# A change to a kernel

A Trainium2 kernel in Tile. Each change is traced through the code before it is run; then its result is given, and at the end why.

## The inputs

From the reference program:

~~~python
D_MODEL = 1024
BATCH = 1
SEQ = 256
DEPTH = 2
MLA_HEADS = 8
MLA_Q_LORA = 256
MLA_KV_LORA = 128
MLA_NOPE = 64
MLA_ROPE = 32
MLA_V = 64
MLA_WIDTH = MLA_HEADS * MLA_V
DIFF_HEADS = 4
DIFF_HEAD_DIM = 64
DIFF_WIDTH = DIFF_HEADS * 2 * DIFF_HEAD_DIM
DIFF_ROT = DIFF_HEAD_DIM // 4
ROPE_THETA = 500000.0
Q_BLOCK = 128
DEEPNORM_ALPHA = (2 * DEPTH) ** 0.25
DEEPNORM_BETA = (8 * DEPTH) ** -0.25
LN_EPS = 1e-5
RMS_EPS = 1e-6
IN_SPLITS = (MLA_Q_LORA, MLA_KV_LORA, MLA_ROPE, MLA_WIDTH,
             DIFF_WIDTH, DIFF_WIDTH, DIFF_WIDTH, DIFF_WIDTH, 2 * D_MODEL)
IN_COLS = sum(IN_SPLITS)
GRID_W = 64
CTX_LEN = 256
N_MIXERS = 2
N_HEADS = 16
N_KV_HEADS = 4
HEAD_DIM = 64
GROUP = N_HEADS // N_KV_HEADS
Q_WIDTH = N_HEADS * HEAD_DIM
KV_WIDTH = N_KV_HEADS * HEAD_DIM
WINDOW = 128
BLOCK = 128
SPAN = BLOCK + 2 * WINDOW
ROPE_BASE = 10000.0
AXIS_DIM = HEAD_DIM // 2
FOURIER_GROUPS = 4
FOURIER_GROUP_CH = D_MODEL // FOURIER_GROUPS
D_FF = 2816
N_MOD = 9
NEG_INF = -1e30
def setup_inputs(seed=0):
    out = dict(first_inputs(seed))
    for name, value in second_inputs(seed + 1).items():
        if name != "x":
            out[name + "_2"] = value
    return out
def setup_inputs(seed=0):
    import zlib
    import numpy as np
    out = dict(_drawn_inputs(seed))
    spreads = {}
    factors = {'g_q': 8.0,
     'w_q_up': 3.138,
     'g_kv': 8.0,
     'w_kv_up': 2.707,
     'diff_lambda': 3.002,
     'g_diff': 8.0,
     'w_branch_a': 2.687,
     'b_merge': 8.0,
     'mod_b_2': 4.091,
     'attn_bqkv_2': 8.0,
     'attn_sink_2': 8.0}
    for name, (base, spread) in spreads.items():
        noise = np.random.default_rng([zlib.crc32(name.encode()), seed]).standard_normal(out[name].shape)
        drawn = base * np.exp(spread * noise) if base else spread * noise
        out[name] = __import__('jax').numpy.asarray(drawn.astype(out[name].dtype))
    for name, factor in factors.items():
        out[name] = (out[name] * factor).astype(out[name].dtype)
    return out
~~~

## The kernel

This version passes the check below. Parts that the changes do not touch are left out, as marked.

~~~python
import math
from contextlib import ExitStack
import numpy as np
import concourse.bass as bass
import concourse.tile as tile
from concourse import mybir
from concourse._compat import with_exitstack
from concourse.masks import make_identity
F32 = mybir.dt.float32
F32R = mybir.dt.float32r
BF16 = mybir.dt.bfloat16
AF = mybir.ActivationFunctionType
ALU = mybir.AluOpType
AX = mybir.AxisListType
D, S, DEPTH = 1024, 256, 2
KD = D // 128
D_FF = 2816
KF = D_FF // 128
ALPHA = (2.0 * DEPTH) ** 0.25
MLA_SCALE = 1.0 / math.sqrt(96)
LAM_INIT = [0.8 - 0.6 * math.exp(-0.3 * l) for l in range(DEPTH)]
PAIRS = [((2 * g) * 4 + i, (2 * g + 1) * 4 + i) for g in range(2) for i in range(4)]
COL = {}
def _col(name, n):
    COL[name] = (sum(w for _, w in COL.values()), n)
for _l in range(DEPTH):
    _col(f"g_q{_l}", 2)
    _col(f"g_kv{_l}", 1)
    _col(f"g_diff{_l}", 1)
    _col(f"b_merge{_l}", 16)
# ... lines 31 to 39 left out
NC = sum(w for _, w in COL.values())
NHL = 4
NRAW = 5
class Net:
    def __init__(self, ctx, tc, d, stop=None):
        self.ctx, self.tc, self.nc, self.d, self.stop = ctx, tc, tc.nc, d, stop
        pool = lambda name, **k: ctx.enter_context(tc.tile_pool(name=name, **k))
        self.const = pool("const", bufs=1)
        self.wp = pool("wp", bufs=1)
        self.big = pool("big", bufs=1)
        self.tmp = pool("tmp", bufs=1)
        self.ps = pool("ps", bufs=1, space=bass.MemoryType.PSUM)
# ... lines 52 to 57 left out
    def A(self, shape, dtype, name):
        return self.big.tile(shape, dtype, tag="A", bufs=15, name=name)
    def t1(self, shape=(128, 256), dtype=F32, name="t1"):
        return self.tmp.tile(list(shape), dtype, tag="t1", bufs=6, name=name)
    def t2(self, shape=(128, 512), dtype=F32, name="t2"):
        return self.tmp.tile(list(shape), dtype, tag="t2", bufs=4, name=name)
    def small(self, n, name="sm"):
        return self.tmp.tile([128, n], F32, tag="sm", bufs=12, name=name, padded_shape=[128, 8])
    def mm(self, shape, name="mmps"):
        return self.ps.tile(shape, F32, tag="mm", bufs=4, name=name)
    def tr(self, shape, name="trps"):
        return self.ps.tile(shape, F32, tag="tr", bufs=2, name=name)
    def o(self, shape, name="ops"):
        return self.ps.tile(shape, F32, tag="o", bufs=2, name=name)
    def col(self, name, j=0, n=1):
        o, w = COL[name]
        return self.cols[:, o + j:o + j + n]
    def piece(self, src, parts=1, ahead=False):
        nc, n = self.nc, src.shape[-1]
        raw = self.wp.tile([128, 1024], F32, tag="raw", bufs=NRAW, name="raw")
# ... lines 78 to 80 left out
        else:
            hi = self.wp.tile([128, 1024], F32R, tag="hi", bufs=NHL, name="hi")
            lo = self.wp.tile([128, 1024], F32R, tag="lo", bufs=NHL, name="lo")
        for i in range(parts):
            c = slice(i * n // parts, (i + 1) * n // parts)
            nc.sync.dma_start(out=raw[:, c], in_=src[:, c])
            nc.scalar.activation(hi[:, c], raw[:, c], AF.Copy)
            nc.vector.tensor_tensor(lo[:, c], raw[:, c], hi[:, c], op=ALU.subtract)
        self.bg()
        return hi, lo
    def after(self, i):
        return self.tc.issue_after(i.ins)
    def mm3(self, out, w, x, start, stop):
        (wh, wl), (xh, xl) = w, x
        mm = self.nc.tensor.matmul
        mm(out, wh, xh, start=start, stop=False)
        mm(out, wh, xl, start=False, stop=False)
        self.last_mm = mm(out, wl, xh, start=False, stop=stop)
    def split(self, hi, lo, src, lo_eng=None):
        self.nc.scalar.activation(hi, src, AF.Copy)
        (lo_eng or self.nc.vector).tensor_tensor(lo, src, hi, op=ALU.subtract)
    def bg(self):
        self.bg_acc += self.bg_rate
        while self.bg_acc >= 1.0:
            self.bg_acc -= 1.0
            self.bg_step()
    def bg_step(self):
        while self.bgq:
            try:
                next(self.bgq[0])
                return
            except StopIteration:
                self.bgq.pop(0)
    def bg_until(self, key):
        while key not in self.mods_done:
            self.bg_step()
    def mod_task(self, l, r, half, vecs):
        nc = self.nc
        accs = [self.tmp.tile([128, 512], F32, tag="acc", bufs=2, name="acc") for _ in vecs]
        for kc in range(4):
            raw = self.wp.tile([128, 1024], F32, tag="raw", bufs=NRAW, name="mraw")
            nc.sync.dma_start(out=raw, in_=self.d["mod_w"][l, r, half, kc])
            for k2 in range(2):
                k = 2 * kc + k2
                w = raw[:, k2 * 512:(k2 + 1) * 512]
                for v, acc in zip(vecs, accs):
                    s = self.silu_c[:, v * KD + k:v * KD + k + 1]
                    if k == 0:
                        nc.vector.tensor_scalar(acc, w, s, None, op0=ALU.mult)
                    else:
                        nc.vector.scalar_tensor_tensor(acc, w, s, acc, op0=ALU.mult, op1=ALU.add)
            if kc < 3:
                yield
        pend = []
        for v, acc in zip(vecs, accs):
            parts = []
            for i in range(3):
                p = self.tmp.tile([128, 512], BF16, tag="modp", bufs=3, name="modp")
                if i < 2:
                    nc.scalar.activation(p, acc, AF.Copy)
                if i == 0:
                    nc.vector.tensor_tensor(acc, acc, p, op=ALU.subtract)
                elif i == 2:
                    nc.vector.tensor_tensor(p, acc, parts[1], op=ALU.subtract)
                parts.append(p)
            yield
            ps = self.tr([128, 4], name="modps")
            for jb in range(4):
                for i, p in enumerate(parts):
                    nc.tensor.matmul(ps[:, jb:jb + 1], p[:, jb * 128:(jb + 1) * 128], self.ones_bf,
                                     start=(i == 0), stop=(i == 2))
            c0 = r * KD + half * 4
            nc.vector.tensor_tensor(self.mod[l, v][:, c0:c0 + 4], ps, self.col(f"modb{l}", c0, 4), op=ALU.add)
        if half == 1:
            self.mods_done.add((l, r))
        yield
    def modcol(self, l, v, r, j=0, n=KD):
        return self.mod[l, v][:, r * KD + j:r * KD + j + n]
    def ln_new(self, zc, early=None):
        st = dict(zc=zc, early=early)
        for nm in ("C", "S1", "S2"):
            st[nm] = self.tmp.tile([128, 256], F32, tag="lnp", bufs=6, name="ln" + nm)
        return st
    def ln_block(self, st, j, ps, ax, gate):
        nc, zc = self.nc, st["zc"]
        if j == 1:
            with self.after(self.last_mm):
                cs = self.col_sums([[st["z0"]]], 1.0 / 128)
                cb = self.tr([128, 256], name="c_bc")
                self.bcast(cb, cs)
            nc.scalar.activation(st["C"], cb, AF.Copy)
            nc.vector.tensor_tensor(zc[:, 0], st["z0"], st["C"], op=ALU.subtract)
            nc.scalar.activation(st["S2"], zc[:, 0], AF.Square)
            nc.gpsimd.tensor_copy(st["S1"], zc[:, 0])
            if st.get("early"):
                self.early_block(st["early"], 0, zc[:, 0])
        comb = (lambda out, a: nc.vector.scalar_tensor_tensor(out, ps, gate, a, op0=ALU.mult, op1=ALU.add)) \
            if gate is not None else (lambda out, a: nc.vector.tensor_tensor(out, ps, a, op=ALU.add))
        z = zc[:, j]
        if j == 0:
            z0 = self.t1(name="z0")
            comb(z0, ax)
            st["z0"] = z0
            return
        else:
            axc = self.t1(name="axc")
            nc.gpsimd.tensor_tensor(axc, ax, st["C"], op=ALU.subtract)
            comb(z, axc)
        if st.get("early"):
            self.early_block(st["early"], j, z)
        if j == KD - 1:
            sq = self.t1(name="sq")
            nc.scalar.activation(sq, z, AF.Square)
            st["sq"] = sq
        else:
            sq = self.t1(name="sq")
            nc.scalar.activation(sq, z, AF.Square)
            nc.gpsimd.tensor_tensor(st["S1"], st["S1"], z, op=ALU.add)
            nc.gpsimd.tensor_tensor(st["S2"], st["S2"], sq, op=ALU.add)
    def col_sums(self, rows, scale):
        nc, n = self.nc, len(rows)
        sp = self.tr([n, 256], name="sum_ps")
        flat = [(i, t, j == 0 and i == 0, j == len(r) - 1 and i == n - 1) for i, r in enumerate(rows) for j, t in enumerate(r)]
        for i, t, first, last in flat:
            nc.tensor.matmul(sp, self.sel[:, 2 * i:2 * i + 2][:, :n] if n == 2 else self.sel[:, 0:1], t,
                             start=first, stop=last)
        sb = self.t1((128, 256), name="sum_sb")
        nc.scalar.activation(sb[0:n], sp, AF.Copy, scale=scale)
        tp = self.tr([128, 2, n], name="sum_tp")
        for t in range(2):
            nc.tensor.transpose(tp[:, t], sb[0:n, t * 128:(t + 1) * 128], self.ident[0:n, 0:n])
        sm = self.small(2 * n)
        nc.vector.tensor_copy(sm.rearrange("p (s t) -> p t s", s=n), tp)
        return sm
    def bcast(self, ps, cols):
        for t in range(2):
            self.nc.tensor.transpose(ps[:, t * 128:(t + 1) * 128],
                                     cols[:, t:t + 1].to_broadcast([128, 128]), self.ident)
    def rstd(self, out, mean_sq, eps, n):
        nc = self.nc
        v = self.small(n, "v")
        nc.vector.tensor_scalar(v, mean_sq, 1.0, eps, op0=ALU.mult, op1=ALU.add)
        nc.gpsimd.tensor_tensor(out, v, self.neg_half[:, :n], op=ALU.pow)
    def ln_stats(self, st):
        nc, zc = self.nc, st["zc"]
        sm = self.col_sums([[st["S1"], zc[:, KD - 1]], [st["S2"], st["sq"]]], 1.0 / D)
        db = self.tr([128, 256], name="d_bc")
        self.bcast(db, sm[:, 0:2])
        nd, r = [self.tmp.tile([128, 256], F32, tag="lnp", bufs=6, name=nm) for nm in ("lnD", "lnR")]
        nc.scalar.activation(nd, db, AF.Copy, scale=-1.0)
        m2 = self.small(2)
        nc.vector.tensor_tensor(m2, sm[:, 0:2], sm[:, 0:2], op=ALU.mult)
        var = self.small(2)
        nc.vector.tensor_tensor(var, sm[:, 2:4], m2, op=ALU.subtract)
        rs = self.small(2)
        self.rstd(rs, var, 1e-5, 2)
        rb = self.tr([128, 256], name="r_bc")
        self.bcast(rb, rs)
        nc.scalar.activation(r, rb, AF.Copy)
        st["nd"], st["r"] = nd, r
    def ln_apply(self, st, js, outs):
        nc, zc = self.nc, st["zc"]
        for j in js:
            nc.vector.tensor_tensor(zc[:, j], zc[:, j], st["nd"], op=ALU.add)
            nc.vector.tensor_tensor(zc[:, j], zc[:, j], st["r"], op=ALU.mult)
            outs(j, zc[:, j])
    def ln_finish(self, st, outs):
        self.ln_stats(st)
        self.ln_apply(st, range(KD), outs)
    def affine_hl(self, hi, lo, n, a, b):
        nc = self.nc
        nc.scalar.activation(hi, n, AF.Identity, scale=a, bias=b)
        h = self.t1(name="h32")
        nc.scalar.activation(h, n, AF.Identity, scale=a, bias=b)
        nc.vector.tensor_tensor(lo, h, hi, op=ALU.subtract)
    def early_new(self, ab):
        nc = self.nc
        ts = [self.A([128, 2, 3, 258], F32R, "early") for _ in range(3)]
        abk = ab.rearrange("p (i k) -> p k i", i=2)
        for q, t in enumerate(ts):
            n = 3 if q < 2 else 2
            src = abk[:, 3 * q:3 * q + n]
            nc.scalar.activation(t[:, 0, :n, 256:258], src, AF.Copy)
            nc.vector.tensor_tensor(t[:, 1, :n, 256:258], src, t[:, 0, :n, 256:258], op=ALU.subtract)
        return dict(ab=ab, g=lambda i, k: ts[k // 3][:, i, k % 3])
    def early_block(self, ea, j, z):
        nc, a = self.nc, ea["ab"][:, j:j + 1]
        hi, lo = ea["g"](0, j)[:, :256], ea["g"](1, j)[:, :256]
        h = self.t1(name="g32")
        nc.scalar.activation(hi, z, AF.Copy, scale=a)
        nc.vector.tensor_scalar(h, z, a, None, op0=ALU.mult)
        nc.vector.tensor_tensor(lo, h, hi, op=ALU.subtract)
    def early_fix(self, st, ps):
        nc, m = self.nc, ps.shape[0]
        w = self.small(2, "aw")[0:m]
        nc.vector.tensor_copy(w, ps[:, 256:258])
        t = self.t1(name="fix")[0:m]
        nc.vector.scalar_tensor_tensor(t, st["nd"][0:m], w[:, 0:1], ps[:, :256], op0=ALU.mult, op1=ALU.add)
        nc.vector.tensor_tensor(t, t, st["r"][0:m], op=ALU.mult)
        return t, w[:, 1:2]
    def mod_affine(self, g, b, l, v, rshift, name):
        nc = self.nc
        ab = self.const.tile([128, 2 * KD], F32, name="ab_" + name)
        nc.vector.scalar_tensor_tensor(ab[:, :KD], self.modcol(l, v, rshift + 1), 1.0, g, op0=ALU.add, op1=ALU.mult)
        nc.vector.scalar_tensor_tensor(ab[:, KD:], self.modcol(l, v, rshift + 1), 1.0, b, op0=ALU.add, op1=ALU.mult)
        nc.vector.tensor_tensor(ab[:, KD:], ab[:, KD:], self.modcol(l, v, rshift), op=ALU.add)
        return ab
    def scaled(self, g, n, s, name):
        t = self.const.tile([128, n], F32, name=name)
        self.nc.vector.tensor_scalar(t, g, s, None, op0=ALU.mult)
        return t
    def setup(self):
        nc, d, const = self.nc, self.d, self.const
        self.cols = const.tile([128, NC], F32, name="cols")
        nc.sync.dma_start(out=self.cols, in_=d["cols"])
        self.tab1 = const.tile([128, 3, 256], F32, tag="tab", name="tab1")
        nc.sync.dma_start(out=self.tab1, in_=d["tab1"])
        self.ident = const.tile([128, 128], F32, name="ident")
        make_identity(nc, self.ident)
        self.ident_bf = const.tile([128, 128], BF16, name="ident_bf")
        nc.vector.tensor_copy(self.ident_bf, self.ident)
        for nm, val, n, dt in (("neg_half", -0.5, 8, F32), ("ones_bf", 1.0, 1, BF16)):
            t = const.tile([128, n], dt, name=nm)
            nc.vector.memset(t, val)
            setattr(self, nm, t)
        self.sel = const.tile([128, 4], F32, name="sel")
        nc.vector.memset(self.sel, 0.0)
        nc.vector.memset(self.sel[:, 0:4:3], 1.0)
        self.nlam = [self.lam(l) for l in range(DEPTH)]
        self.silu_c = const.tile([128, 2 * KD], F32, name="silu_c")
        with self.after(self.lam_exp):
            nc.scalar.activation(self.silu_c, self.col("c", 0, 2 * KD), AF.Silu)
        self.mod = {}
        for l, v in ((0, 0), (0, 1), (1, 0)):
            self.mod[l, v] = const.tile([128, (5 if v else 9) * KD], F32, name=f"mod{l}{v}")
        self.mods_done = set()
        for l in range(2):
            for r in range(9):
                for half in range(2):
                    self.bgq.append(self.mod_task(l, r, half, [0, 1] if l == 0 and r < 5 else [0]))
    def proj_block(self, w, xhl, out):
        wh, wl = w
        m = out.shape[0]
        for k in range(KD):
            self.mm3(out, (wh[:, k * m:(k + 1) * m], wl[:, k * m:(k + 1) * m]), xhl(k), k == 0, k == KD - 1)
    def lam(self, l):
        nc = self.nc
        lp = self.t2((128, 4, 64), name="lp")
        nc.sync.dma_start(out=lp, in_=self.d["lam"][l].partition_broadcast(128))
        pr = self.t1((128, 2, 64), name="lpr")
        nc.vector.tensor_tensor(pr, lp[:, 0:4:2, :], lp[:, 1:4:2, :], op=ALU.mult)
        s = self.small(2, "lams")
        nc.vector.reduce_sum(s, pr, axis=AX.X)
        e = self.small(2, "lame")
        self.lam_exp = nc.scalar.activation(e, s, AF.Exp)
        nl = self.const.tile([128, 1], F32, name=f"neglam{l}")
        nc.vector.scalar_tensor_tensor(nl, e[:, 1:2], -LAM_INIT[l], e[:, 0:1], op0=ALU.add, op1=ALU.subtract)
        return nl
    def rms(self, src_list, sq_list, gcols, scale, eps, name):
        nc = self.nc
        sp = self.col_sums([sq_list], scale)
        r = self.small(2)
        self.rstd(r, sp, eps, 2)
        yield
        rb = self.tr([128, 256], name="rms_bc")
        self.bcast(rb, r)
        outs = []
        for i, src in enumerate(src_list):
            h = self.t1(name="rmsn")
            nc.vector.scalar_tensor_tensor(h, src, gcols[:, i:i + 1], rb, op0=ALU.mult, op1=ALU.mult)
            outs.append(h)
        yield outs
    def block1(self, l, src, ln_next):
# ... lines 354 to 356 left out
        W = d["w_in"][l]
        tab = self.tab1
        cos_m, sin_m = tab[:, 2], tab[:, 2]
        nlam = self.nlam[l]
        gdiff = self.scaled(self.col(f"g_diff{l}"), 1, 1.0 - LAM_INIT[l], f"gdiff{l}")
        self.bg_rate = 0.0
        st = src.get("st")
        raw = []
        if st is None:
            for i in range(4):
                w = src["first"].pop(0) if src["first"] else self.piece(W[i] if i < 3 else d["w_kr"][l])
                ps = self.mm([128, 256])
                self.proj_block(w, xhl, ps[0:64] if i == 3 else ps)
                raw.append((ps, None))
        else:
            self.ln_stats(st)
            ex = lambda k: [st["early"]["g"](i, k) for i in range(2)]
            pss = []
            for i in range(4):
                ps = self.mm([128, 258])
                ps = ps[0:64] if i == 3 else ps
                self.proj_block(st["ahead"][i], ex, ps)
                pss.append(ps)
                if i == 1:
                    self.ln_apply(st, range(0, 3), src["outs"])
                    raw.append(self.early_fix(st, pss[0]))
            self.ln_apply(st, range(3, KD), src["outs"])
            raw += [self.early_fix(st, ps) for ps in pss[1:]]
        def biased(out, i, func=AF.Identity):
            ps, b = raw[i]
            if b is None:
                nc.scalar.activation(out, ps, AF.Copy if func == AF.Identity else func)
            else:
                nc.scalar.activation(out, ps, func, bias=b)
        cq, cqsq = [], []
        for i in range(2):
            t, q = self.t1(name="cq"), self.t1(name="cqsq")
            biased(t, i)
            biased(q, i, AF.Square)
            cq.append(t), cqsq.append(q)
        rms_q = self.rms(cq, cqsq, self.col(f"g_q{l}", 0, 2), 1.0 / 256, 1e-6, "cq")
        next(rms_q)
        cqhl = self.t2((128, 2, 256), F32R, name="cqh"), self.t2((128, 2, 256), F32R, name="cql")
        ckv, ckvsq = self.t1(name="ckv"), self.t1(name="ckvsq")
        biased(ckv, 2)
        biased(ckvsq, 2, AF.Square)
        rms_kv = self.rms([ckv], [ckvsq], self.col(f"g_kv{l}"), 1.0 / 128, 1e-6, "ckv")
        next(rms_kv)
        kvhl = self.t2((128, 2, 256), F32R, name="kvhl")
        kvh, kvl = kvhl[:, 0], kvhl[:, 1]
        def low_rank():
            for i, t in enumerate(next(rms_q)):
                self.split(cqhl[0][:, i], cqhl[1][:, i], t)
            self.split(kvh, kvl, next(rms_kv)[0])
        if st is None:
            krr = raw[3][0]
        else:
            krr = self.t1(name="krr")
            biased(krr[0:64], 3)
        kr, kr2 = self.t1(name="kr"), self.t1(name="kr2")
        nc.vector.tensor_tensor(kr[0:32], krr[0:32], cos_m[0:32], op=ALU.mult)
        nc.vector.tensor_tensor(kr2[0:32], krr[32:64], sin_m[32:64], op=ALU.mult)
        nc.vector.tensor_tensor(kr[0:32], kr[0:32], kr2[0:32], op=ALU.add)
        krh = self.t1(dtype=F32R, name="krh")
        nc.scalar.activation(krh[0:32], kr[0:32], AF.Copy)
        nc.vector.tensor_tensor(kr[0:32], kr[0:32], krh[0:32], op=ALU.subtract)
        ka = [self.A([128, 8, 256], F32R, nm) for nm in ("kah", "kal")]
        self.bg_rate = self.rates["gate"]
        sg = self.A([128, 2, 4, 256], F32, "sg")
        qa = [self.A([128, 8, 256], F32R, nm) for nm in ("qah", "qal")]
        va = [self.A([128, 2, 4, 3, 64], F32R, nm) for nm in ("vah", "val")]
        for v in va:
            nc.gpsimd.memset(v[:, :, :, 1, :].bitcast(F32), 0.0)
        wq, wkv = [], []
        def branch_gate(g, j):
            ps = self.mm([128, 256])
            self.proj_block(self.piece(W[3 + 4 * g + j]), xhl, ps)
            nc.scalar.activation(sg[:, g, j], ps, AF.Silu)
        def q_up(hp, h2):
            if h2 == 0:
                wq.append(self.piece(d["w_q_up"][l, hp]))
            wh, wl = wq[hp]
            ps = self.mm([128, 2, 256])
            for i in range(2):
                hh = h2 * 2 + i
                for k in range(2):
                    cs = slice((k * 4 + hh) * 128, (k * 4 + hh + 1) * 128)
                    self.mm3(ps[:, i], (wh[:, cs], wl[:, cs]), (cqhl[0][:, k], cqhl[1][:, k]), k == 0, k == 1)
            q32, r2 = self.t2((128, 2, 256), name="q32"), self.t2((128, 2, 256), name="q32b")
            nc.scalar.activation(q32[0:64], ps[0:64], AF.Copy)
            both = lambda t: t.rearrange("p (o c) -> p o c", o=1).to_broadcast([32, 2, 256])
            nc.vector.tensor_tensor(q32[64:96], ps[64:96], both(cos_m[64:96]), op=ALU.mult)
            nc.vector.tensor_tensor(r2[64:96], ps[96:128], both(sin_m[96:128]), op=ALU.mult)
            nc.vector.tensor_tensor(q32[64:96], q32[64:96], r2[64:96], op=ALU.add)
            hs = slice(hp * 4 + h2 * 2, hp * 4 + h2 * 2 + 2)
            self.split(qa[0][0:96, hs], qa[1][0:96, hs], q32[0:96])
        def k_up(h2):
            if not wkv:
                wkv.append(self.piece(d["w_kv_up"][l]))
            wh, wl = wkv[0]
            ps = self.mm([128, 2, 256])
            for i in range(2):
                cs = slice((h2 * 2 + i) * 64, (h2 * 2 + i + 1) * 64)
                self.mm3(ps[0:64, i], (wh[:, cs], wl[:, cs]), (kvh, kvl), True, True)
            hs = slice(h2 * 2, h2 * 2 + 2)
            for i, k in enumerate((krh.bitcast(F32), kr)):
                nc.scalar.activation(ka[i][64:96, hs], k[0:32].rearrange("p (o c) -> p o c", o=1).to_broadcast([32, 2, 256]), AF.Copy)
            self.split(ka[0][0:64, hs], ka[1][0:64, hs], ps[0:64])
        def v_up(t):
            wh, wl = wkv[0]
            ps = self.mm([128, 4, 2, 64])
            ts = slice(t * 128, (t + 1) * 128)
            self.mm3(ps, (kvh[:, ts], kvl[:, ts]), (wh[:, 512:], wl[:, 512:]), True, True)
            self.split(va[0][:, t, :, 0:3:2], va[1][:, t, :, 0:3:2], ps)
        for g, j, extra in ((0, 0, []), (0, 1, []), (0, 2, [(q_up, 0, 0)]), (0, 3, [(q_up, 0, 1)]), (1, 0, [(q_up, 1, 0)]),
# ... lines 472 to 476 left out
            for f, *a in extra:
                f(*a)
            if st is not None:
                src["late"](4 * g + j, st["zc"][:, 4 * g + j])
        self.bg_rate = self.rates["rope"]
        shuf = [(i ^ 8) if i < 16 else i for i in range(32)]
        qk = []
        for g in range(2):
            t = self.A([128, 2, 4, 256], F32R, "qkd")
            for j in range(4):
                ps = self.mm([128, 256])
                self.proj_block(self.piece(W[11 + 4 * g + j]), xhl, ps)
                self.rope(t[:, 0, j], t[:, 1, j], ps, tab[:, 0], tab[:, 1], shuf)
            qk.append(t)
        qd, kd = qk
        vd = self.A([128, 2, 2, 512], F32R, "vd")
        for c in range(2):
            pss = [self.mm([128, 256]) for _ in range(2)]
            for kh in range(2):
                wh, wl = self.piece(W[19 + 2 * c + kh])
                for t in range(2):
                    for k4 in range(4):
                        k = kh * 4 + k4
                        ts = slice(t * 128, (t + 1) * 128)
                        cs = slice(k4 * 256, (k4 + 1) * 256)
                        self.mm3(pss[t], (xh[:, k, ts], xl[:, k, ts]), (wh[:, cs], wl[:, cs]), k == 0, k == KD - 1)
            for t in range(2):
                cs = slice(c * 256, (c + 1) * 256)
                self.split(vd[:, 0, t, cs], vd[:, 1, t, cs], pss[t])
        self.bg_rate = self.rates["attn"]
        gt = [self.A([128, 8, 256], F32, f"gate{g}") for g in range(2)]
        gates = list(range(16))
        def gate():
            if gates:
                j = gates.pop(0)
                ps = self.mm([128, 256])
                self.proj_block(self.piece(W[23 + j]), xhl, ps)
                nc.scalar.activation(gt[j // 8][:, j % 8], ps, AF.Identity, bias=self.col(f"b_merge{l}", j))
        yb = self.A([128, 2, 4, 256], F32R, "yb")
        ya_box = []
        def diff_scores(h):
            scs = [self.mm([128, 2, 256], name="sc") for c in range(2)]
            rw = [slice(0, 64), slice(64, 128)]
            for qb in range(2):
                qs = slice(qb * 128, (qb + 1) * 128)
                for i, (a, b) in enumerate(((0, 0), (0, 1), (1, 0))):
                    for c in range(2):
                        nc.tensor.matmul(scs[c][:, qb], qd[rw[c], a, h, qs], kd[rw[c], b, h], start=(i == 0), stop=(i == 2))
            ps, den, rec = [], self.small(4, "den"), self.small(4, "rec")
            for c in range(2):
                nm = self.small(2, "nm")
                nc.vector.reduce_max(nm, scs[c], axis=AX.X, negate=True)
                nc.vector.tensor_scalar(nm, nm, 0.125, None, op0=ALU.mult)
                p = self.t2((128, 2, 256), name="p")
                for qb in range(2):
                    nc.scalar.activation(p[:, qb], scs[c][:, qb], AF.Exp, scale=0.125, bias=nm[:, qb:qb + 1],
                                         accum_out=den[:, 2 * c + qb:2 * c + qb + 1])
                ps.append(p)
            nc.vector.reciprocal(rec, den)
            nc.vector.tensor_scalar(rec[:, 2:4], rec[:, 2:4], nlam, None, op0=ALU.mult)
            for qb in range(2):
                nc.scalar.activation(ps[0][:, qb], ps[0][:, qb], AF.Copy, scale=rec[:, qb:qb + 1])
                nc.vector.scalar_tensor_tensor(ps[0][:, qb], ps[1][:, qb], rec[:, 2 + qb:3 + qb], ps[0][:, qb], op0=ALU.mult, op1=ALU.add)
            return ps[0]
        def transposed(p):
            tp = self.tr([128, 2, 256], name="tp")
            for qb in range(2):
                for kb in range(2):
                    nc.tensor.transpose(tp[:, kb, qb * 128:(qb + 1) * 128], p[:, qb, kb * 128:(kb + 1) * 128], self.ident)
            pth, ptl = self.t2((128, 2, 256), F32R, name="pth"), self.t2((128, 2, 256), F32R, name="ptl")
            self.split(pth, ptl, tp)
            return pth, ptl
        def diff_av(h, pt):
            pth, ptl = pt
            ov = self.o([128, 256])
            for kb in range(2):
                vs = slice(h * 128, (h + 1) * 128)
                self.mm3(ov, (vd[:, 0, kb, vs], vd[:, 1, kb, vs]), (pth[:, kb], ptl[:, kb]), kb == 0, kb == 1)
            sq, os = self.t1(name="osq"), self.t1(name="osg")
            nc.scalar.activation(sq, ov, AF.Square)
            nc.vector.tensor_tensor(os, ov, sg[:, 1, h], op=ALU.mult)
            return os, sq
        def diff_out(h, oo):
            rms = self.rms([oo[0]], [oo[1]], gdiff, 1.0 / 128, 1e-5, "yb")
            def rest():
                self.split(yb[:, 0, h], yb[:, 1, h], next(rms)[0])
            return (lambda: next(rms)), rest
        mla = {}
        def mla_scores(hd):
            if hd % 2 == 0:
                mla["den"] = self.small(4, "den")
            den, e = mla["den"], hd % 2
            sc = self.mm([128, 2, 256], name="sc")
            for qb in range(2):
                qs = slice(qb * 128, (qb + 1) * 128)
                self.mm3(sc[:, qb], (qa[0][0:96, hd, qs], qa[1][0:96, hd, qs]), (ka[0][0:96, hd], ka[1][0:96, hd]), True, True)
            nm = self.small(2, "nm")
            nc.vector.reduce_max(nm, sc, axis=AX.X, negate=True)
            nc.vector.tensor_scalar(nm, nm, MLA_SCALE, None, op0=ALU.mult)
            p = self.t2((128, 2, 256), name="p")
            for qb in range(2):
                mla["exp"] = nc.scalar.activation(p[:, qb], sc[:, qb], AF.Exp, scale=MLA_SCALE, bias=nm[:, qb:qb + 1],
                                                  accum_out=den[:, 2 * e + qb:2 * e + qb + 1])
            if e == 1:
                mla["rec"] = self.small(4, "rec")
                nc.vector.reciprocal(mla["rec"], den)
            return p
        def mla_av(hd, pt):
            pr, e = hd // 2, hd % 2
            if e == 0:
                mla["ov"] = self.o([128, 256])
            ov = mla["ov"]
            for kb in range(2):
                vv = [v[:, kb, pr, e:e + 2] for v in va]
                self.mm3(ov, vv, (pt[0][:, kb], pt[1][:, kb]), e == 0 and kb == 0, e == 1 and kb == 1)
            return ov
        def mla_out(hd, ov):
            if hd % 2 == 0:
                return None, None
            pr = hd // 2
            if not ya_box:
                ya_box.append(self.A([128, 2, 4, 256], F32R, "ya"))
            ya = ya_box[0]
            w = self.pair_wide(mla["rec"])
            os = self.t1(name="osg")
            nc.vector.tensor_tensor(os, ov, sg[:, 0, pr], op=ALU.mult)
            def rest():
                nc.vector.tensor_tensor(os, os, self.pair_bcast(w), op=ALU.mult)
                self.split(ya[:, 0, pr], ya[:, 1, pr], os)
# ... lines 606 to 609 left out
        rest = None
        for i, (sc_, av_, out_, h) in enumerate(steps):
            pt = transposed(ps_.pop(i))
            if i + 1 < len(steps):
                ps_[i + 1] = steps[i + 1][0](steps[i + 1][3])
            gate()
# ... lines 616 to 632 left out
        if l == 0:
            for q in range(4):
                nc.scalar.activation(ax[:, 2 * q:2 * q + 2], ax[:, 2 * q:2 * q + 2], AF.Copy, scale=ALPHA)
        with self.after(mla["exp"]):
            for q in range(4):
# ... lines 638 to 642 left out
        for j in range(8):
            wh, wl = self.piece(d["w_branch"][l, j])
            ps = self.mm([128, 2, 256])
            for g, y in enumerate((ya, yb)):
                for k in range(4):
                    cs = slice((g * 4 + k) * 128, (g * 4 + k + 1) * 128)
                    self.mm3(ps[:, g], (wh[:, cs], wl[:, cs]), (y[:, 0, k], y[:, 1, k]), k == 0, k == 3)
            u, v = self.t1(name="mu"), self.t1(name="mv")
            nc.vector.tensor_tensor(u, ps[:, 0], gt[0][:, j], op=ALU.mult)
            nc.vector.tensor_tensor(v, ps[:, 1], gt[1][:, j], op=ALU.mult)
            nc.gpsimd.tensor_tensor(u, u, v, op=ALU.add)
            self.split(mh[:, j], ml[:, j], u)
            if src.get("side"):
# ... lines 656 to 658 left out
    def out_proj(self, wsrc, hl, ax, gate, early, ahead=()):
        st = self.ln_new(self.A([128, 8, 256], F32, "zc"), self.early_new(early) if early is not None else None)
        st["ahead"], ahead = [], list(ahead)
        for j in range(8):
            ps = self.mm([128, 256])
            if j >= 4 and ahead:
                st["ahead"].append(self.piece(ahead.pop(0), ahead=True))
            self.proj_block(self.piece(wsrc(j)), lambda k: (hl[0][:, k], hl[1][:, k]), ps)
            self.ln_block(st, j, ps, ax[:, j], gate and gate(j))
        return st
    @staticmethod
    def flat(ap):
        return ap.rearrange("p a b -> p (a b)")
    def pair_wide(self, rec):
        w = self.t1((128, 2, 2, 64), name="rbw")
        self.nc.gpsimd.tensor_copy(w, rec.rearrange("p (e q o) -> p q e o", e=2, o=1).to_broadcast([128, 2, 2, 64]))
        return w
    def pair_bcast(self, w):
        rb = self.tr([128, 256], name="rb")
        for qb in range(2):
            self.nc.tensor.transpose(rb[:, qb * 128:(qb + 1) * 128], w[:, qb].rearrange("p e c -> p (e c)"), self.ident)
        return rb
    def rope(self, hi, lo, ps, cos, sin, shuf, bias=None, scale=1.0):
        nc = self.nc
        a, b = self.t1(name="ra"), self.t1(name="rb")
        if bias is None:
            nc.scalar.activation(a, ps, AF.Copy)
        else:
            nc.scalar.activation(a, ps, AF.Identity, bias=bias, scale=scale)
        self.rope_sb(a, b, cos, sin, shuf)
        self.split(hi, lo, a)
    def rope_sb(self, a, b, cos, sin, shuf):
        nc = self.nc
        nc.vector.stream_shuffle(b, a, shuf)
        nc.gpsimd.tensor_tensor(a, a, cos, op=ALU.mult)
        nc.vector.tensor_tensor(b, b, sin, op=ALU.mult)
        nc.vector.tensor_tensor(a, a, b, op=ALU.add)
    def h_tiles(self, n, name):
        if n == 512:
            t = [[self.A([128, 4, 512], F32R, f"{name}{i}{q}") for q in range(2)] for i in range(2)]
            return lambda i, j, s=slice(0, 512): t[i][j // 4][:, j % 4, s]
        t = [self.A([128, 8, 256], F32R, f"{name}{i}") for i in range(2)]
        return lambda i, j, s=slice(0, 256): t[i][:, j, s]
    def next_input(self, src):
        nc, pr = self.nc, src["prep"]
        h = src["hx"] if "hx" in src else self.h_tiles(256, "h")
        ab, s = pr["ab"], src.get("s", slice(0, 256))
        ax = self.A([128, 8, 256], F32, "ax") if pr["ga"] is not None else None
        def outs(j, n):
            self.affine_hl(h(0, j, s), h(1, j, s), n, ab[:, j:j + 1], ab[:, KD + j:KD + j + 1])
        def late():
            for j in range(KD):
                nc.scalar.activation(ax[:, j], src["st"]["zc"][:, j], AF.Identity, scale=pr["ga"][:, j:j + 1], bias=pr["ba"][:, j:j + 1])
        return h, ax, outs, late
    def prep(self, l, jln, ln, rshift, name, v=0, ax=True):
        g, b = self.col(f"g{l}{jln}", 0, KD), self.col(f"b{l}{jln}", 0, KD)
        self.bg_until((ln, rshift + 1))
        return dict(ab=self.mod_affine(g, b, ln, v, rshift, name),
                    ga=self.scaled(g, KD, ALPHA, "ga" + name) if ax else None,
                    ba=self.scaled(b, KD, ALPHA, "ba" + name) if ax else None)
    def ffn(self, l, f, src, nxt, ahead):
        nc, d = self.nc, self.d
        st = src["st"]
        h, ax, outs, late = self.next_input(src)
        tiles = []
# ... lines 724 to 738 left out
        st = self.ln_new(self.A([128, 8, 256], F32, "zc"), self.early_new(pr["ab"]) if ahead else None)
# ... lines 740 to 749 left out
        return dict(st=st, prep=pr)
    def ff_ahead(self, l, f):
        return [self.d["ffn_wi"][l, f, m, :, i * 1024:(i + 1) * 1024] for m in range(2) for i in (1, 0)]
    def ff_early(self, l, f, st, m):
        g = st["early"]["g"]
        ex = lambda k: (g(0, k), g(1, k))
        pss = [(self.o if m == 2 else self.mm)([128, 258], name="early_ps") for _ in range(2)]
        for i in (1, 0):
            w = st["ahead"].pop(0) if st["ahead"] else self.piece(self.d["ffn_wi"][l, f, m, :, i * 1024:(i + 1) * 1024])
            self.proj_block(w, ex, pss[i])
        return pss
    def ff_early_out(self, st, m, pss, tiles):
        nc = self.nc
        if m % 4 == 0:
            tiles.append(self.A([128, 4, 2, 256], F32R, "hf"))
        t = tiles[-1]
        ug, bg_ = self.early_fix(st, pss[1])
        ua, ba = self.early_fix(st, pss[0])
        nc.scalar.activation(ug, ug, AF.Silu, bias=bg_)
        nc.vector.scalar_tensor_tensor(ua, ua, ba, ug, op0=ALU.add, op1=ALU.mult)
        self.split(t[:, m % 4, 0], t[:, m % 4, 1], ua)
    def ff_up(self, l, f, h, n, early, m, tiles):
        nc, d = self.nc, self.d
        per = 2048 // (2 * n)
# ... lines 774 to 835 left out
    def gate_cols(self, l, v, r):
        c = self.modcol(l, v, 3 * r + 2)
        if r != 1:
            c = self.scaled(c, KD, 0.5, f"gate{l}{v}{r}")
        return lambda j: c[:, j:j + 1]
    def attention(self, ins_x, src_c, nxt):
# ... lines 842 to 845 left out
        W = d["wqkv"]
        bv = self.t1(name="bv")
        nc.sync.dma_start(out=bv, in_=d["bv"].partition_broadcast(128))
        sink = self.const.tile([128, 16], F32, name="sink")
# ... lines 850 to 856 left out
        def q_block(b):
            ps = self.mm([128, 256])
            self.proj_block(self.piece(W[b]), lambda k: (h(0, k, xs), h(1, k, xs)), ps)
            self.rope(q[0][:, b], q[1][:, b], ps, cos, sin, shuf, bias=bq8[:, b:b + 1], scale=0.125)
# ... lines 861 to 890 left out
        def scores(b, qb):
# ... lines 892 to 895 left out
            P = pair[b]
# ... lines 897 to 920 left out
        def probs(b, qb, ps):
            qs = slice(qb * 128, (qb + 1) * 128)
            for e in range(2):
                pt = pair[b]["pt"][e]
                tp = self.tr([128, 4, 128], name="tp")
                for kb in range(4):
                    nc.tensor.transpose(tp[:, kb], ps[e][:, kb * 128:(kb + 1) * 128], self.ident)
                self.split(pt[:, 0, :, qs], pt[:, 1, :, qs], tp)
# ... lines 929 to 955 left out
        st = self.out_proj(lambda j: d["attn_wo"][j], oT, ax, self.gate_cols(0, 0, 1), pr["ab"], self.ff_ahead(0, 1))
        return dict(st=st, prep=pr)
# ... lines 958 to 989 left out
        st = self.out_proj(lambda j: d["fourier_wo"][j], f, ax, self.gate_cols(1, 0, 1), pr["ab"], self.ff_ahead(1, 1))
        return dict(st=st, prep=pr)
    def run(self):
# ... lines 993 to 995 left out
        first = [self.piece(d["w_in"][0, 0], 2)]
# ... lines 997 to 1004 left out
        st = self.block1(0, dict(h=xh, l=xl, first=first, x=d["x"]), self.col("lng0", 0, 2 * KD))
        xh, xl = self.A([128, 8, 256], F32R, "xh"), self.A([128, 8, 256], F32R, "xl")
        spill = [self.dram.tile([128, 8, 256], F32, name=f"x_spill{i}") for i in range(2)]
        def spilled(i):
            g, b = self.col(f"lng{i}", 0, KD), self.col(f"lnb{i}", 0, KD)
            ga, ba = self.scaled(g, KD, ALPHA, f"gas{i}"), self.scaled(b, KD, ALPHA, f"bas{i}")
            def put(j, n):
                a = self.t1(name="axsp")
                nc.scalar.activation(a, n, AF.Identity, scale=ga[:, j:j + 1], bias=ba[:, j:j + 1])
                nc.sync.dma_start(out=spill[i][:, j], in_=a)
            return put
        put0, put1 = spilled(0), spilled(1)
        def outs0(j, n):
            self.affine_hl(xh[:, j], xl[:, j], n, self.col("lng0", j), self.col("lnb0", j))
        h00 = []
        def ctx_in(j):
            if j == 0:
                self.bg_until((0, 1))
                h00.append(self.h_tiles(512, "h00"))
                h00.append(self.A([128, 8, 256], F32, "ctx32"))
                nc.sync.dma_start(out=h00[1], in_=d["ctx"])
                one = self.const.tile([128, 2 * KD], F32, name="onez")
                nc.vector.memset(one[:, :KD], 1.0)
                nc.vector.memset(one[:, KD:], 0.0)
                h00.append(self.mod_affine(one[:, :KD], one[:, KD:], 0, 1, 0, "c00"))
            h, ab = h00[0], h00[2]
            self.affine_hl(h(0, j, slice(0, 256)), h(1, j, slice(0, 256)), h00[1][:, j], ab[:, j:j + 1], ab[:, KD + j:KD + j + 1])
        st = self.block1(1, dict(h=xh, l=xl, st=st, outs=outs0, late=put0, side=ctx_in, x=spill[0]), None)
# ... lines 1033 to 1035 left out
        def outs1(j, n):
            s = slice(256, 512)
            self.affine_hl(h00(0, j, s), h00(1, j, s), n, abx[:, j:j + 1], abx[:, KD + j:KD + j + 1])
            put1(j, n)
        self.ln_finish(st, outs1)
        self.tab2 = self.const.tile([128, 2, 256], F32, tag="tab", name="tab2")
        nc.sync.dma_start(out=self.tab2, in_=d["tab2"])
        self.mask = self.const.tile([128, 2, 128], BF16, name="mask")
# ... lines 1044 to 1059 left out
        res = self.A([128, 8, 256], F32, "res")
        def last(j, n):
            nc.scalar.activation(res[:, j], n, AF.Identity, scale=self.col("g12", j), bias=self.col("b12", j))
            if j % 2:
                nc.sync.dma_start(out=d["out"][:, j - 1:j + 1], in_=res[:, j - 1:j + 1])
        self.ln_finish(src["st"], last)
def _blocks(w, n=128):
    K, C = w.shape
    return np.ascontiguousarray(w.reshape(K // 128, 128, C // n, n).transpose(2, 1, 0, 3)).reshape(C // n, 128, -1)
def _colsof(v):
    return v.reshape(-1, 128).T
def _tables():
    f = np.float32
    pos = np.arange(S, dtype=f)
    def ang(theta, half, p):
        inv = (f(theta) ** (-np.arange(half, dtype=f) / f(half))).astype(f)
        return (p[:, None] * inv[None, :]).astype(f)
# ... lines 1077 to 1108 left out
    return dict(tab1=tab1, tab2=tab2, mask=mask, dft=dft)
def layout(x, w_in, g_q, w_q_up, g_kv, w_kv_up, diff_lambda, g_diff, w_branch_a, w_branch_b, b_merge,
           w_out, ln_gamma, ln_beta, c_2, ctx_2, c_ctx_2, mod_w_2, mod_b_2, ln_g_2, ln_b_2, ffn_wi_2,
           ffn_wo_2, attn_wqkv_2, attn_bqkv_2, attn_wo_2, attn_sink_2, fourier_wo_2):
# ... lines 1113 to 1115 left out
    def half_cols(w, cols):
        b = [np.ascontiguousarray(w[kh * 512:(kh + 1) * 512, cols:cols + 256].reshape(4, 128, 256).transpose(1, 0, 2)).reshape(128, 1024)
             for kh in range(2)]
        return b
# ... lines 1120 to 1171 left out
def build(ctx: ExitStack, tc: tile.TileContext, d, stop=None):
    Net(ctx, tc, d, stop).run()
def kernel(**inputs):
# ... lines 1175 to 1178 left out
    d = {k: nc.dram_tensor("in_" + k, v.shape, mybir.dt.from_np(v.dtype), kind="ExternalInput").ap()
         for k, v in arrays.items()}
    d["out"] = nc.dram_tensor("out_x", (128, KD, S), F32, kind="ExternalOutput").ap()
# ... lines 1182 to 1187 left out
~~~

## The check

Each version is built for the chip and then run in the instruction-level simulator with its race detector on. The run must end, and the outputs must be finite and agree with the reference within bounds. A version can fail by a data race, a semaphore race, a deadlock, NaN or inf, wrong values, a read of memory that it has not written, or a refusal by the build. The simulator fills memory that was never written with NaN and refuses most reads of bytes that still belong to an earlier tile. Tile gives a tile its slot at its first write; tiles of one tag take their slots in the order in which the code first writes them, while other ready work may be reordered; a deadlock over slots is found when the kernel is built.

## Change 1, to the kernel above

~~~diff
--- before.py
+++ after.py
@@ -165,9 +165,8 @@
         nc, zc = self.nc, st["zc"]
         if j == 1:
             with self.after(self.last_mm):
-                cs = self.col_sums([[st["z0"]]], 1.0 / 128)
                 cb = self.tr([128, 256], name="c_bc")
-                self.bcast(cb, cs)
+                nc.tensor.matmul(cb, self.mean128, st["z0"], start=True, stop=True)
             nc.scalar.activation(st["C"], cb, AF.Copy)
             nc.vector.tensor_tensor(zc[:, 0], st["z0"], st["C"], op=ALU.subtract)
             nc.scalar.activation(st["S2"], zc[:, 0], AF.Square)
@@ -198,20 +197,13 @@
             nc.gpsimd.tensor_tensor(st["S1"], st["S1"], z, op=ALU.add)
             nc.gpsimd.tensor_tensor(st["S2"], st["S2"], sq, op=ALU.add)
     def col_sums(self, rows, scale):
-        nc, n = self.nc, len(rows)
-        sp = self.tr([n, 256], name="sum_ps")
-        flat = [(i, t, j == 0 and i == 0, j == len(r) - 1 and i == n - 1) for i, r in enumerate(rows) for j, t in enumerate(r)]
-        for i, t, first, last in flat:
-            nc.tensor.matmul(sp, self.sel[:, 2 * i:2 * i + 2][:, :n] if n == 2 else self.sel[:, 0:1], t,
-                             start=first, stop=last)
-        sb = self.t1((128, 256), name="sum_sb")
-        nc.scalar.activation(sb[0:n], sp, AF.Copy, scale=scale)
-        tp = self.tr([128, 2, n], name="sum_tp")
-        for t in range(2):
-            nc.tensor.transpose(tp[:, t], sb[0:n, t * 128:(t + 1) * 128], self.ident[0:n, 0:n])
-        sm = self.small(2 * n)
-        nc.vector.tensor_copy(sm.rearrange("p (s t) -> p t s", s=n), tp)
-        return sm
+        ps = self.tr([128, 2 * len(rows)], name="sum_ps")
+        for i, tiles in enumerate(rows):
+            for t in range(2):
+                for j, z in enumerate(tiles):
+                    self.nc.tensor.matmul(ps[:, 2 * i + t:2 * i + t + 1], z[:, t * 128:(t + 1) * 128], self.ones[scale],
+                                          start=j == 0, stop=j == len(tiles) - 1)
+        return ps
     def bcast(self, ps, cols):
         for t in range(2):
             self.nc.tensor.transpose(ps[:, t * 128:(t + 1) * 128],
@@ -223,17 +215,17 @@
         nc.gpsimd.tensor_tensor(out, v, self.neg_half[:, :n], op=ALU.pow)
     def ln_stats(self, st):
         nc, zc = self.nc, st["zc"]
-        sm = self.col_sums([[st["S1"], zc[:, KD - 1]], [st["S2"], st["sq"]]], 1.0 / D)
+        sp = self.col_sums([[st["S1"], zc[:, KD - 1]], [st["S2"], st["sq"]]], D)
+        sm = self.small(4)
+        nc.vector.tensor_copy(sm, sp)
         db = self.tr([128, 256], name="d_bc")
         self.bcast(db, sm[:, 0:2])
         nd, r = [self.tmp.tile([128, 256], F32, tag="lnp", bufs=6, name=nm) for nm in ("lnD", "lnR")]
         nc.scalar.activation(nd, db, AF.Copy, scale=-1.0)
-        m2 = self.small(2)
-        nc.vector.tensor_tensor(m2, sm[:, 0:2], sm[:, 0:2], op=ALU.mult)
-        var = self.small(2)
-        nc.vector.tensor_tensor(var, sm[:, 2:4], m2, op=ALU.subtract)
-        rs = self.small(2)
-        self.rstd(rs, var, 1e-5, 2)
+        m2, v, rs = self.small(2), self.small(2), self.small(2)
+        nc.vector.scalar_tensor_tensor(m2, sm[:, 0:2], -1.0, sm[:, 0:2], op0=ALU.mult, op1=ALU.mult)
+        nc.vector.scalar_tensor_tensor(v, m2, 1e-5, sm[:, 2:4], op0=ALU.add, op1=ALU.add)
+        nc.gpsimd.tensor_tensor(rs, v, self.neg_half[:, :2], op=ALU.pow)
         rb = self.tr([128, 256], name="r_bc")
         self.bcast(rb, rs)
         nc.scalar.activation(r, rb, AF.Copy)
@@ -303,9 +295,12 @@
             t = const.tile([128, n], dt, name=nm)
             nc.vector.memset(t, val)
             setattr(self, nm, t)
-        self.sel = const.tile([128, 4], F32, name="sel")
-        nc.vector.memset(self.sel, 0.0)
-        nc.vector.memset(self.sel[:, 0:4:3], 1.0)
+        self.ones = {}
+        for n in (D, 256, 128):
+            self.ones[n] = const.tile([128, 1], F32, name=f"ones{n}")
+            nc.vector.memset(self.ones[n], 1.0 / n)
+        self.mean128 = const.tile([128, 128], F32, name="mean128")
+        nc.vector.memset(self.mean128, 1.0 / 128)
         self.nlam = [self.lam(l) for l in range(DEPTH)]
         self.silu_c = const.tile([128, 2 * KD], F32, name="silu_c")
         with self.after(self.lam_exp):
@@ -394,13 +389,13 @@
             biased(t, i)
             biased(q, i, AF.Square)
             cq.append(t), cqsq.append(q)
-        rms_q = self.rms(cq, cqsq, self.col(f"g_q{l}", 0, 2), 1.0 / 256, 1e-6, "cq")
+        rms_q = self.rms(cq, cqsq, self.col(f"g_q{l}", 0, 2), 256, 1e-6, "cq")
         next(rms_q)
         cqhl = self.t2((128, 2, 256), F32R, name="cqh"), self.t2((128, 2, 256), F32R, name="cql")
         ckv, ckvsq = self.t1(name="ckv"), self.t1(name="ckvsq")
         biased(ckv, 2)
         biased(ckvsq, 2, AF.Square)
-        rms_kv = self.rms([ckv], [ckvsq], self.col(f"g_kv{l}"), 1.0 / 128, 1e-6, "ckv")
+        rms_kv = self.rms([ckv], [ckvsq], self.col(f"g_kv{l}"), 128, 1e-6, "ckv")
         next(rms_kv)
         kvhl = self.t2((128, 2, 256), F32R, name="kvhl")
         kvh, kvl = kvhl[:, 0], kvhl[:, 1]
@@ -557,7 +552,7 @@
             nc.vector.tensor_tensor(os, ov, sg[:, 1, h], op=ALU.mult)
             return os, sq
         def diff_out(h, oo):
-            rms = self.rms([oo[0]], [oo[1]], gdiff, 1.0 / 128, 1e-5, "yb")
+            rms = self.rms([oo[0]], [oo[1]], gdiff, 128, 1e-5, "yb")
             def rest():
                 self.split(yb[:, 0, h], yb[:, 1, h], next(rms)[0])
             return (lambda: next(rms)), rest
~~~

### Trace

1. The diff, in order.
   - `ln_block`, j == 1: the `col_sums` and `bcast` pair becomes one matmul of `self.mean128` against `z0` into `cb` (tag "tr", [128,256]).
   - `col_sums`: one "tr" tile [128, 2n] is written by one-column matmuls and returned in PSUM. The `sum_sb` tile (tag "t1"), the second "tr" tile and one "sm" tile go.
   - `ln_stats`: passes `D`, copies `sp` into `sm`, and folds variance and epsilon into two vector instructions plus a gpsimd pow.
   - `setup`: `sel` goes; `ones[1024]`, `ones[256]`, `ones[128]` and `mean128` come.
   - Three `rms` calls pass 256, 128, 128 as divisors.

2. `ln_block`. The output is `lhsT.T @ rhs`, so cb[p, s] = sum over k of (1/128)·z0[k, s] for every p. The old code formed the mean per token, put it in columns and transposed the broadcast back, giving cb[p, t*128+q] = mean of token t*128+q. The value is the same. `z0` is F32 [128,256], written by `comb(z0, ax)` at j == 0; `mean128` is F32 [128,128]. The output is 1024 bytes per partition, inside one 2 KiB bank. The instruction is on TensorE, so `self.after(self.last_mm)` adds an edge to a matmul already issued for j = 1. No cycle arises, because `last_mm` does not depend on `cb`.

3. `col_sums` shapes. For n = 2, the stationary operand is `z[:, t*128:(t+1)*128]` [128 by 128], the moving operand is `ones[scale]` [128,1], and the output is [128,1] at column 2i+t. i=0,t=0 gives column 0; i=0,t=1 column 1; i=1,t=0 column 2; i=1,t=1 column 3. Row q of column t is the sum for token t*128+q. That is the old "(s t)" layout, so `sm[:, 0:2]` are means and `sm[:, 2:4]` mean squares. For n = 1, columns 0 and 1 are written and `rstd` reads both. Nothing unwritten is read.

4. Do the start flags break a neighbour's sum? The Trainium skill's PSUM page says that a `first_mm` clears the written bits of the whole bank in the quadrants, not the data. First group: column 0 start with `S1`, then column 0 adds `zc[:, 7]`. Only then does column 1 start and clear column 0's bits. Column 0 is already complete and its data stays. The last group, column 3, starts with `S2` and adds `sq`. For `cq`, the two tiles in a group are likewise adjacent in the inner `j` loop. Each group closes before the next opens.

5. Could the scheduler pull the column 1 start ahead of the column 0 add while `zc[:, 7]` is late? Both write one PSUM tile, and two TensorE instructions on one bank of a tensor keep queue order as traced. The PSUM page states that matmuls start and complete in program order, so the clear cannot land inside the open group.

6. Operand types. `S1`, `S2`, `zc`, `sq`, `cqsq`, `ckvsq` and `osq` are plain F32, matching the F32 ones, so no float32r operand with one column appears. PE reads them all in SBUF.

7. Is the returned PSUM tile given to an engine that cannot read it? In `rms`, `sp` goes to `rstd`, where `nc.vector.tensor_scalar(v, mean_sq, ...)` reads PSUM with one tensor input. The gpsimd pow reads `v` and `neg_half`, both SBUF. In `ln_stats`, `tensor_copy(sm, sp)` moves it to SBUF first, and `bcast` then uses `sm` as stationary on PE, which needs SBUF. All legal.

8. Arithmetic in `ln_stats`. `m2` = (mean·-1)·mean = -mean². `v` = (-mean² + 1e-5) + mean_sq = var + eps. The pow with -0.5 gives 1/std. The direct gpsimd call replaces `rstd`, whose multiply by 1.0 and add of eps are now folded in. Scale: 1.0/1024 in `ones[D]`, with seven blocks in `S1` and the eighth in `zc[:, 7]`: complete.

9. Slots. "tr" has two. `ln_stats` now takes sum_ps, d_bc, r_bc: sum_ps is freed by the copy, d_bc by the `nd` activation. In `rms`, sum_ps is freed by `rstd` before the yield, so nothing is held across it. "sm" first writes run sm, m2, v, rs, the order of the code, and 12 slots exist; one fewer is used per `rms`. "t1" use falls. With `rms_q` and `rms_kv`, two generators can be between steps, yet each holds only `r`. No wait is added to a held slot.

10. New names. `self.ones` is filled in `setup`, before block 1 runs; `D` is the module's 1024, since the local is `d`. Keys asked for are D, 256, 128: all present. Distinct `name=` values keep const tiles apart, as `neg_half` and `ones_bf` both assigned to `t` must be. Possible callers in the left-out lines with an old fractional scale, or uses of `sel` there, are not visible.

11. Space. Visible pools, bytes per partition: A 15·8192 = 122880; raw 20480; hi and lo 32768; t1 6144; t2 8192; lnp 6144; acc 4096; modp 3072; sm 384. Sum 204160. Const tiles include tab 3072, ident 512, ident_bf 256, mod 736, mask 512, and `cols` of unseen width. An estimate with the const tiles near 8000 in all, the unseen ones included, gives about 212200 against about 208 KiB. The change adds 512 + 3·32 - 32 = 576 bytes. The estimate stays under, narrowly, but `NC`'s width and some tiles are left out, so the exact total cannot be formed. This remains the one open risk.

12. Correction to step 9 on the removed waits: the `sum_sb` activation and its transposes leave together, and Tile derives the new PE-to-vector dependence from the read of `ps`. No reader remains of the removed tile.

13. Weighing. No visible read, flag, value or slot order fails. The riskiest new access is the set of one-column groups sharing a bank in `col_sums`; it is closed by the inner `for j, z in enumerate(tiles)` loop with `start=j == 0`, which finishes each column first. A space refusal is possible through the 576 bytes but not shown. The forecast is a pass.

Verdict before the run: it passes the check (chance of passing: 84 in 100).

### Result

The version deadlocked.

~~~text
DeadlockException: Deadlock detected!
Tile tab2_6256 (needed by I-6257, InstDMACopy from kernel.py::1037) is waiting for a slot of tag 'tab' of pool 'const' (bufs=1); all of that tag's slots are held by tab1_104.
Tile cqsq_3305 (needed by I-3307, InstActivation from kernel.py::385) is waiting for a slot of tag 't1' of pool 'tmp' (bufs=6); all of that tag's slots are held by cq_3300, cq_3304, cqsq_3301, fix_3287, fix_3292, fix_3297.
Tile hi_3640 (needed by I-3643, InstActivation from kernel.py::87) is waiting for a slot of tag 'hi' (without tag= or offset=, a tile's tag is its name) of pool 'wp' (bufs=4); all of that tag's slots are held by hi_3479, hi_3516, hi_3572, hi_3603.
Tile modp_4438 (needed by I-4439, InstActivation from kernel.py::140) is waiting for a slot of tag 'modp' (without tag= or offset=, a tile's tag is its name) of pool 'tmp' (bufs=3); all of that tag's slots are held by modp_3738, modp_3741, modp_3743.
Tile raw_3881 (needed by I-3884, InstDMACopy from kernel.py::86) is waiting for a slot of tag 'raw' (without tag= or offset=, a tile's tag is its name) of pool 'wp' (bufs=5); all of that tag's slots are held by raw_3639, raw_3695, raw_3726, raw_3771, raw_3841.
If the tiles on a line above must be live at the same time, raise bufs= for their tag or give some of them another tag.
  line 1177, in kernel: with tile.TileContext(nc) as tc:
~~~

## Trying a fix

The message's `t1` line has `cqsq_3305` waiting while `fix_3287`, `fix_3292`, `fix_3297`, `cq_3300`, `cqsq_3301` and `cq_3304` hold all six slots. In block 1 with `st`, the last three `fix` tiles stay live; `fix_3287`, feeding the second query pair, goes only once `cqsq_3305` is written. Formerly `col_sums` read the first `cqsq` in one matmul, which freed it. The new `for t` outside `for j` puts its second-half matmul behind the second `cqsq`'s first-half one, in TensorE order: a circle. The other tag lines follow downstream. The pair needs a seventh place. Tag `lnp` has six slots of the same 1024 bytes, with only `lnD` and `lnR` possibly live here, and this keeps each column's group closed. Swapping the loops would need new start flags; a seventh `t1` costs space.

~~~diff
--- before.py
+++ after.py
@@ -386,5 +386,6 @@
         cq, cqsq = [], []
         for i in range(2):
-            t, q = self.t1(name="cq"), self.t1(name="cqsq")
+            t = self.t1(name="cq")
+            q = self.tmp.tile([128, 256], F32, tag="lnp", bufs=6, name="cqsq")
             biased(t, i)
             biased(q, i, AF.Square)
~~~

With both `cqsq` tiles in `lnp`, `t1` holds three `fix` and two `cq` tiles, five of six, so both squares can be written and the sums run. `lnp` needs four slots here, `lnD` and `lnR` among them; `lnC`, `lnS1` and `lnS2` are released by work that waits on no `cqsq`. No byte is added. Later, `ckv` and `ckvsq` fill `t1` to six exactly, which fits. A left-out user of `lnp` or a hidden second fault remains possible. Chance of passing: 87 in 100.

The patched version passed the check.

The build now finds no slot deadlock, and the simulated run passes; the patched version was not run on a chip. The patch cures the fault: the squares no longer need `t1` slots, the sums keep their order, and no part of the change is given up. In `lnp`, `lnD`, `lnR` and the two `cqsq` tiles take four of the six slots in all. Reordering the loops in `col_sums` with other start flags is another place, untested.

## Why change 1 failed

The rule: a tag has only its `bufs` slots, and a slot is free again only once every access to its tile is done. Before the change, the single matmul over all 256 columns was the first square's last reader and waited for no later tile, so its slot always came back in time for the second square.

On a chip. The build stops while the instructions are being ordered, so no program exists and nothing reaches a chip.

The trace in hindsight. Step 9 is false where it says "No wait is added to a held slot". That "t1" use falls holds for the number of tiles, but not for how long the first `cqsq` keeps its slot. The step counted the removed `sum_sb` but never counted the live "t1" tiles at `biased(q, i, AF.Square)`, nor asked when each operand of `col_sums` is last read. Steps 4 and 5 had the facts: column 1 starts only after column 0 has taken both tiles, and that order is fixed. They were used for written bits alone.

Four `early_fix` calls, each returning a "t1" tile, then two `cq` and two `cqsq` against `bufs=6`, set beside `for t in range(2)` outside `for j, z in enumerate(tiles)`, would have shown it. The patched version leaves that loop order alone and takes the squares out of the count.

Step 9's "each holds only `r`" is also false: `src_list` stays live across the yield, so `oo[0]`, `cq` and `ckv` keep their slots. Step 11 is false where it calls space "the one open risk": the slots of "t1" were another. Step 13 repeats the error of step 9 when it says that no slot order fails and forecasts a pass.

To carry over. When a change adds or moves a read of a pooled tile, as where a reduction now reads each of its tiles more than once, find that tile's last read and ask whether it now waits, directly or through an engine's queue, for a tile not yet written; then count the tag's live slots at that write.
